# A change to a kernel

A Trainium2 kernel in Tile. Each change is traced through the code before it is run; then its result is given, and at the end why.

## The inputs

From the reference program:

~~~python
D_MODEL = 2048
BATCH = 1
SEQ = 256
DEPTH = 1
CTX_LEN = 256
GRID_W = 64
Q_BLOCK = 128
ROPE_THETA = 10000.0
EPS = 1e-6
ADA_CHUNKS = 6
A_HEADS = 16
A_KV_HEADS = 4
A_HEAD_DIM = 128
B_HEADS = 8
B_HEAD_DIM = 64
B_V_DIM = 2 * B_HEAD_DIM
A_Q = A_HEADS * A_HEAD_DIM
A_KV = A_KV_HEADS * A_HEAD_DIM
B_QK = B_HEADS * 2 * B_HEAD_DIM
B_V = B_HEADS * B_V_DIM
KV_WIDTH = 2 * A_KV + B_QK + B_V
IN_WIDTH = KV_WIDTH + A_Q + B_QK + 2 * D_MODEL
D_FF = -(-8 * D_MODEL // (3 * 256)) * 256
kernel_name = "hybrid_gqa_diffattn_prefix_dit_block"
_drawn_inputs = setup_inputs
def setup_inputs(seed: int = 0) -> dict:
    key = jax.random.key(seed)
    ks = jax.random.split(key, 24)
    f32 = jnp.float32
    L = DEPTH
    def w(k, shape, fan_in, s=1.0):
        return jax.random.normal(k, shape, f32) * (s * fan_in ** -0.5)
    def gain(k, shape):
        return 1.0 + 0.05 * jax.random.normal(k, shape, f32)
    return {
        'x': jax.random.normal(ks[0], (BATCH, SEQ, D_MODEL), f32),
        'c': jax.random.normal(ks[1], (BATCH, D_MODEL), f32),
        'ctx': jax.random.normal(ks[2], (BATCH, CTX_LEN, D_MODEL), f32),
        'c_ctx': jax.random.normal(ks[3], (D_MODEL,), f32),
        'w_ada': w(ks[4], (L, D_MODEL, ADA_CHUNKS * D_MODEL), D_MODEL, 0.5),
        'b_ada': 0.02 * jax.random.normal(ks[5], (L, ADA_CHUNKS * D_MODEL), f32),
        'norm1_g': gain(ks[6], (L, D_MODEL)),
        'w_in': w(ks[7], (L, D_MODEL, IN_WIDTH), D_MODEL),
        'q_norm_a': gain(ks[8], (L, A_HEAD_DIM)),
        'k_norm_a': gain(ks[9], (L, A_HEAD_DIM)),
        'q_norm_b': gain(ks[10], (L, B_HEAD_DIM)),
        'k_norm_b': gain(ks[11], (L, B_HEAD_DIM)),
        'lam_q1': 0.1 * jax.random.normal(ks[12], (L, B_HEAD_DIM), f32),
        'lam_k1': 0.1 * jax.random.normal(ks[13], (L, B_HEAD_DIM), f32),
        'lam_q2': 0.1 * jax.random.normal(ks[14], (L, B_HEAD_DIM), f32),
        'lam_k2': 0.1 * jax.random.normal(ks[15], (L, B_HEAD_DIM), f32),
        'subln_g': gain(ks[16], (L, B_V_DIM)),
        'w_br_a': w(ks[17], (L, A_Q, D_MODEL), A_Q),
        'w_br_b': w(ks[18], (L, B_V, D_MODEL), B_V),
        'w_out': w(ks[19], (L, D_MODEL, D_MODEL), D_MODEL),
        'norm2_g': gain(ks[20], (L, D_MODEL)),
        'w_ff_gate': w(ks[21], (L, D_MODEL, D_FF), D_MODEL),
        'w_ff_up': w(ks[22], (L, D_MODEL, D_FF), D_MODEL),
        'w_ff_down': w(ks[23], (L, D_FF, D_MODEL), D_FF),
    }
def setup_inputs(seed=0):
    import zlib
    import numpy as np
    out = dict(_drawn_inputs(seed))
    spreads = {}
    factors = {'norm1_g': 8.0,
     'q_norm_a': 8.0,
     'k_norm_a': 8.0,
     'q_norm_b': 8.0,
     'k_norm_b': 8.0,
     'lam_q1': 8.0,
     'lam_k1': 4.166,
     'lam_q2': 64.0,
     'lam_k2': 8.0,
     'subln_g': 7.505,
     'norm2_g': 3.681}
    for name, (base, spread) in spreads.items():
        noise = np.random.default_rng([zlib.crc32(name.encode()), seed]).standard_normal(out[name].shape)
        drawn = base * np.exp(spread * noise) if base else spread * noise
        out[name] = __import__('jax').numpy.asarray(drawn.astype(out[name].dtype))
    for name, factor in factors.items():
        out[name] = (out[name] * factor).astype(out[name].dtype)
    return out
~~~

## The kernel

This version passes the check below.

~~~python
import math
from contextlib import ExitStack
import numpy as np
import concourse.bass as bass
import concourse.tile as tile
from concourse import mybir
from concourse._compat import with_exitstack
from concourse.masks import make_identity
F32 = mybir.dt.float32
F32R = mybir.dt.float32r
AF = mybir.ActivationFunctionType
ALU = mybir.AluOpType
AX = mybir.AxisListType
P = 128
D = 2048
NKT = D // P
SEQ = 256
CTX = 256
GRID_W = 64
ROPE_THETA = 10000.0
EPS = 1e-6
AH, AKV, AD = 16, 4, 128
BH, BD, BV = 8, 64, 128
KVW = 3072
QA0 = KVW
QB0 = KVW + 2048
GA0 = KVW + 3072
GB0 = GA0 + 2048
DFF = 5632
LAM_INIT = 0.8 - 0.6 * math.exp(-0.3 * 0)
CG = 512
WK = 2
WRAW = 7
BIG = 15
WHI = 3
WLO = 3
TURN = 3
BK = 1000
@with_exitstack
def hybrid_block(ctx: ExitStack, tc: tile.TileContext, t: dict, out: bass.AP):
    nc = tc.nc
    big = ctx.enter_context(tc.tile_pool(name="big", bufs=BIG))
    wp = ctx.enter_context(tc.tile_pool(name="wp", bufs=3))
    tab = ctx.enter_context(tc.tile_pool(name="tab", bufs=1))
    scr = ctx.enter_context(tc.tile_pool(name="scr", bufs=2))
    sm = ctx.enter_context(tc.tile_pool(name="sm", bufs=4))
    dram = ctx.enter_context(tc.tile_pool(name="dram", bufs=1, space=bass.MemoryType.DRAM))
    psum = ctx.enter_context(tc.tile_pool(name="psum", bufs=2, space=bass.MemoryType.PSUM))
    def big_tile(name, dt=F32):
        return big.tile([P, 2048], dt, tag="big", name=name)
    def mm_ps(name="mm"):
        return psum.tile([P, CG], F32, tag="mm", bufs=4, name=name)
    def tp_ps(name="tp"):
        return psum.tile([P, CG], F32, tag="tp", bufs=2, name=name)
    def s_ps(name="s"):
        return psum.tile([P, CG], F32, tag="s", bufs=2, name=name)
    def scratch(name, n=CG, dt=F32, tag="scr", bufs=3):
        return scr.tile([P, n], dt, tag=tag, bufs=bufs, name=name)
    def small(name, n):
        return sm.tile([P, n], F32, tag=f"sm{n}", name=name)
    ident = tab.tile([P, P], F32, name="ident")
    make_identity(nc, ident)
    neghalf = tab.tile([P, 8], F32, name="neghalf")
    nc.gpsimd.memset(neghalf, -0.5)
    ones = tab.tile([P, 32], F32, name="ones")
    nc.gpsimd.memset(ones, 1.0)
    cst = scratch("cst", CG, tag="sq", bufs=2).rearrange("p (k m) -> p k m", m=32)
    nc.gpsimd.memset(cst, 0.0)
    cin = scratch("cin", P)
    nc.sync.dma_start(out=cin[0:16, :], in_=t["c"].rearrange("b (k p) -> (b k) p", p=P))
    nc.sync.dma_start(out=cin[16:32, :], in_=t["c_ctx"].rearrange("(k p) -> k p", p=P))
    tok_in = [big_tile(f"tok{q}").rearrange("p (i c) -> p i c", i=4) for q in range(4)]
    def load_tokens(src, i0):
        for q in range(4):
            nc.sync.dma_start(out=tok_in[q][:, i0:i0 + 2, :],
                              in_=src[0, :, q * CG:(q + 1) * CG].rearrange("(i p) c -> p i c", p=P))
    load_tokens(t["x"], 2)
    vec = scratch("vec", P)[0:64, :]
    nc.sync.dma_start(out=vec[0:32, :], in_=t["b_ada"][:, 0:2 * D].rearrange("l (k p) -> (l k) p", p=P))
    nc.sync.dma_start(out=vec[32:48, :], in_=t["norm1_g"].rearrange("l (k p) -> (l k) p", p=P))
    nc.sync.dma_start(out=vec[48:64, :], in_=t["norm2_g"].rearrange("l (k p) -> (l k) p", p=P))
    ce = scratch("ce", P)[0:32, :]
    cin = cin[0:32, :]
    nc.scalar.activation(out=ce, in_=cin, func=AF.Exp, scale=-1.0)
    nc.vector.tensor_scalar(out=ce, in0=ce, scalar1=1.0, scalar2=None, op0=ALU.add)
    nc.vector.reciprocal(out=ce, in_=ce)
    nc.vector.tensor_tensor(out=ce, in0=ce, in1=cin, op=ALU.mult)
    cps = tp_ps("cps")
    nc.tensor.transpose(out=cps[:, 0:32], in_=ce, identity=ident[0:32, 0:32])
    sc = tab.tile([P, 2, NKT], F32, name="sc")
    nc.vector.tensor_copy(out=sc, in_=cps[:, 0:32].rearrange("p (w k) -> p w k", w=2))
    nc.vector.tensor_copy(out=cst[:, :, 0:2], in_=sc.rearrange("p w k -> p k w"))
    vps = tp_ps("vps")
    nc.tensor.transpose(out=vps[:, 0:64], in_=vec, identity=ident[0:64, 0:64])
    vt = tab.tile([P, 64], F32, name="vt")
    nc.vector.tensor_copy(out=vt, in_=vps[:, 0:64])
    bada = vt[:, 0:32]
    g1 = vt[:, 32:48]
    g2 = vt[:, 48:64]
    last_pow = []
    def rstd_of(ss, n, dim, name):
        r = small(name, n)
        nc.vector.tensor_scalar(out=r, in0=ss, scalar1=1.0 / dim, scalar2=EPS, op0=ALU.mult, op1=ALU.add)
        last_pow.append(nc.gpsimd.tensor_tensor(out=r, in0=r, in1=neghalf[:, 0:n], op=ALU.pow))
        return r
    def row_norm(i, on_act):
        ssq = small("ss_part", 4)
        for q in range(4):
            xt = tok_in[q][:, i, :]
            junk = scratch("junk")
            if on_act:
                nc.scalar.activation(out=junk, in_=xt, func=AF.Square, accum_out=ssq[:, q:q + 1])
            else:
                nc.vector.scalar_tensor_tensor(out=junk, in0=xt, scalar=1.0, in1=xt, op0=ALU.mult, op1=ALU.mult,
                                               accum_out=ssq[:, q:q + 1])
        ss = small("ss_row", 1)
        nc.vector.tensor_reduce(out=ss, in_=ssq, axis=AX.X, op=ALU.add)
        r = rstd_of(ss, 1, D, "rstd_row")
        for q in range(4):
            xt = tok_in[q][:, i, :]
            nc.vector.tensor_scalar(out=xt, in0=xt, scalar1=r, scalar2=None, op0=ALU.mult)
    def small_loads():
        def to_all(dst, nm):
            nc.gpsimd.dma_start(out=dst, in_=t[nm].partition_broadcast(P).rearrange("p l d -> p (l d)"))
        lamv = scratch("lamv", 4 * BD, tag="p", bufs=4).rearrange("p (i c) -> p i c", i=4)
        for i, nm in enumerate(("lam_q1", "lam_q2", "lam_k1", "lam_k2")):
            to_all(lamv[:, i, :], nm)
        gsub = tab.tile([P, BV], F32, name="gsub")
        to_all(gsub, "subln_g")
        gains, cosin = {}, {}
        for br, hd, tag in (("a", AD, "sq"), ("b", BD, "nr")):
            cosin[br] = scratch("cs", 2 * hd, tag="p", bufs=4).rearrange("p (i w c) -> p i w c", i=2, w=2)
            nc.gpsimd.dma_start(out=cosin[br], in_=t[f"rope_{br}"].rearrange("(i p) w c -> p i w c", p=P))
            gains["k" + br] = tab.tile([P, hd], F32, name=f"g_k{br}") if br == "a" else scratch("gk", hd, tag="on", bufs=1)
            gains["q" + br] = scratch("gq", hd, tag=tag, bufs=2)
            for qk in ("q", "k"):
                to_all(gains[qk + br], f"{qk}_norm_{br}")
        return lamv, gsub, gains, cosin
    rope = {}
    neglam = tab.tile([P, 1], F32, name="neglam")
    def tables():
        for br, hd in (("a", AD), ("b", BD)):
            half = hd // 2
            for qk in ("q", "k"):
                g, tb = gains[qk + br], tab.tile([P, 2, 2, hd], F32, name=f"rp_{qk}{br}")
                for i in range(2):
                    for w in range(2):
                        for h in range(2):
                            nc.gpsimd.tensor_tensor(out=tb[:, i, w, h * half:(h + 1) * half], in0=cosin[br][:, i, w, :],
                                                    in1=g[:, h * half:(h + 1) * half], op=ALU.mult)
                rope[qk + br] = tb
        nc.vector.tensor_scalar(out=gsub, in0=gsub, scalar1=1.0 - LAM_INIT, scalar2=None, op0=ALU.mult)
        nc.vector.tensor_tensor(out=lamv[:, 0:2, :], in0=lamv[:, 0:2, :], in1=lamv[:, 2:4, :], op=ALU.mult)
        lam = small("lam", 2)
        nc.vector.tensor_reduce(out=lam, in_=lamv[:, 0:2, :], axis=AX.X, op=ALU.add)
        nc.scalar.activation(out=lam, in_=lam, func=AF.Exp)
        nc.vector.tensor_tensor(out=neglam, in0=lam[:, 1:2], in1=lam[:, 0:1], op=ALU.subtract)
        nc.vector.tensor_scalar(out=neglam, in0=neglam, scalar1=-LAM_INIT, scalar2=None, op0=ALU.add)
    def load_w(src, r0, c0, nk=WK):
        raw = wp.tile([P, WK, CG], F32, tag="wraw", bufs=WRAW, name="wraw")
        nc.sync.dma_start(out=raw[:, 0:nk], in_=src[r0:r0 + nk * P, c0:c0 + CG].rearrange("(k p) c -> p k c", p=P))
        hi = wp.tile([P, WK, CG], F32R, tag="whi", bufs=WHI, name="whi")
        lo = wp.tile([P, WK, CG], F32R, tag="wlo", bufs=WLO, name="wlo")
        nc.scalar.copy(out=hi[:, 0:nk], in_=raw[:, 0:nk])
        nc.vector.tensor_tensor(out=lo[:, 0:nk], in0=raw[:, 0:nk], in1=hi[:, 0:nk].bitcast(F32), op=ALU.subtract)
        return hi, lo
    def mm3(ps, ah, al, wh, wl, first, last):
        nc.tensor.matmul(ps, lhsT=ah, rhs=wh, start=first, stop=False)
        nc.tensor.matmul(ps, lhsT=ah, rhs=wl, start=False, stop=False)
        nc.tensor.matmul(ps, lhsT=al, rhs=wh, start=False, stop=last)
    def split(hi, lo, src):
        nc.scalar.copy(out=hi, in_=src)
        nc.vector.tensor_tensor(out=lo, in0=src, in1=hi.bitcast(F32), op=ALU.subtract)
    class Parts:
        def __init__(self, name, nkt):
            self.name, self.nkt, self.tiles = name, nkt, {}
        def tile4(self, g):
            if g not in self.tiles:
                self.tiles[g] = big_tile(f"{self.name}{g}", F32R).rearrange("p (h k c) -> p h k c", h=2, c=SEQ)
            return self.tiles[g]
        def at(self, kt, c0=0, n=SEQ):
            v = self.tile4(kt // 4)
            return v[:, 0, kt % 4, c0:c0 + n], v[:, 1, kt % 4, c0:c0 + n]
        def four(self, g, c0=0, n=SEQ):
            v = self.tile4(g)
            return v[:, 0, :, c0:c0 + n], v[:, 1, :, c0:c0 + n]
    w_in = t["w_in"][0]
    w_ada = t["w_ada"][0]
    xT = Parts("xT", NKT)
    acc = {}
    for nm, n in (("ka", 1), ("va", 1), ("kb", 2), ("vb", 2)):
        acc[nm] = [big_tile(f"{nm}{i}") for i in range(n)]
    kv_of = [("ka", 0), ("va", 0), ("kb", 0), ("kb", 1), ("vb", 0), ("vb", 1)]
    def ada_cond(k0, nk):
        ncol = nk * P
        kk = 2 * CG // ncol
        mod = []
        for part in range(2):
            aps = s_ps("ada")
            for q in range(0, NKT, kk):
                wt = wp.tile([P, 2 * CG], F32, tag="wraw", bufs=WRAW, name="wada").rearrange("p (k c) -> p k c", c=ncol)
                nc.sync.dma_start(
                    out=wt, in_=w_ada[q * P:(q + kk) * P, part * D + k0 * P: part * D + k0 * P + ncol].rearrange("(k p) c -> p k c", p=P))
                for j in range(kk):
                    g = (q + j) % 4
                    nc.tensor.matmul(aps[32 * g:32 * g + 32, 0:ncol], lhsT=cst[:, q + j, :], rhs=wt[:, j, :],
                                     start=(q + j < 4), stop=(q + j >= NKT - 4))
                if q + kk == NKT:
                    asb = scratch("asb")
                    nc.scalar.copy(out=asb[:, 0:ncol], in_=aps[:, 0:ncol])
                    atp = tp_ps("atp")
                    for j in range(nk):
                        nc.tensor.transpose(out=atp[:, j * P:(j + 1) * P], in_=asb[:, j * P:(j + 1) * P], identity=ident)
                    m = small(f"mod{part}", 8)
                    mv = m[:, 0:2 * nk].rearrange("p (j w) -> p j w", w=2)
                    nc.vector.tensor_reduce(
                        out=mv, in_=atp[:, 0:ncol].rearrange("p (j g m) -> p j m g", g=4, m=32)[:, :, 0:2, :],
                        axis=AX.X, op=ALU.add)
                    nc.vector.tensor_tensor(out=mv, in0=mv,
                                            in1=bada[:, part * NKT + k0: part * NKT + k0 + nk].unsqueeze(2).to_broadcast([P, nk, 2]), op=ALU.add)
                    mod.append(mv)
                yield None
        shift, scale = mod
        nc.vector.scalar_tensor_tensor(out=scale, in0=scale, scalar=1.0,
                                       in1=g1[:, k0:k0 + nk].unsqueeze(2).to_broadcast([P, nk, 2]), op0=ALU.add, op1=ALU.mult)
        cond_of[k0] = (shift, scale)
    cond_of = {}
    cT_of = {}
    def modulated(k0, nk):
        shift, scale = cond_of[k0]
        cT = big_tile("cT", F32R).rearrange("p (h k c) -> p h k c", h=2, c=CTX)
        cT_of[k0] = cT
        for w in range(2):
            for j in range(0, nk, 2):
                tp = tp_ps("xtp")
                hx = scratch("hx")
                m = min(2, nk - j)
                for jj in range(m):
                    kt = k0 + j + jj
                    for i in range(2):
                        c0 = (2 * jj + i) * P
                        nc.tensor.transpose(out=tp[:, c0:c0 + P], identity=ident,
                                            in_=tok_in[kt // 4][:, i + 2 - 2 * w, (kt % 4) * P:(kt % 4 + 1) * P])
                    sl = slice(jj * SEQ, (jj + 1) * SEQ)
                    s_c, b_c = scale[:, j + jj, w:w + 1], shift[:, j + jj, w:w + 1]
                    if jj == 0:
                        nc.vector.tensor_scalar(out=hx[:, sl], in0=tp[:, sl], scalar1=s_c, scalar2=b_c, op0=ALU.mult, op1=ALU.add)
                    else:
                        nc.scalar.activation(out=hx[:, sl], in_=tp[:, sl], func=AF.Identity, scale=s_c, bias=b_c)
                kt = k0 + j
                v, k = (xT.tile4(kt // 4), kt % 4) if w == 0 else (cT, j)
                split(v[:, 0, k:k + m, :], v[:, 1, k:k + m, :], hx[:, 0:m * SEQ].rearrange("p (k c) -> p k c", k=m))
                yield None
    banks = [0]
    def kv_group(si, k0, nk, cg, ws=()):
        nm, idx = kv_of[cg]
        cT = cT_of[k0]
        toks = (2, 3, 0, 1)
        ps = {}
        for tok in toks:
            banks[0] += 1
            ps[tok] = s_ps("mm_s") if banks[0] % BK == 0 else mm_ps()
        order = [(j, tok) for j in range(nk) for tok in toks]
        if ws:
            order.sort(key=lambda e: e[1] < 2)
        wt = {i: w for i, w in enumerate(ws)}
        for n, (j, tok) in enumerate(order):
            if j // WK not in wt:
                wt[j // WK] = load_w(w_in, (k0 + j) * P, cg * CG, min(WK, nk))
            wh, wl = wt[j // WK]
            if tok >= 2:
                ah, al = xT.at(k0 + j, (tok - 2) * P, P)
            else:
                ah, al = cT[:, 0, j, tok * P:(tok + 1) * P], cT[:, 1, j, tok * P:(tok + 1) * P]
            mm3(ps[tok], ah, al, wh[:, j % WK], wl[:, j % WK], j == 0, j == nk - 1)
            if (n + 1) % (2 * nk if ws else 8) == 0 and n + 1 < len(order):
                yield None
        for tok in toks:
            dst = acc[nm][idx][:, tok * CG:(tok + 1) * CG]
            if si == 0:
                nc.scalar.copy(out=dst, in_=ps[tok])
            else:
                nc.vector.tensor_tensor(out=dst, in0=ps[tok], in1=dst, op=ALU.add)
        yield None
    def ada_sum(chunk):
        a = big_tile(f"ada{chunk}")
        nc.gpsimd.memset(a, 0.0)
        nc.gpsimd.dma_start(out=a[0:1, :], in_=t["b_ada"][:, chunk * D:(chunk + 1) * D])
        return a
    def ada_pieces(a, chunk):
        for kt, hf in [(kt, hf) for kt in range(NKT) for hf in range(2)]:
            wt = wp.tile([P, 1024], F32, tag="wraw", bufs=WRAW, name="wada2")
            nc.sync.dma_start(out=wt, in_=w_ada[kt * P:(kt + 1) * P, chunk * D + hf * 1024: chunk * D + (hf + 1) * 1024])
            nc.vector.scalar_tensor_tensor(out=a[:, hf * 1024:(hf + 1) * 1024], in0=wt, scalar=sc[:, 0, kt:kt + 1],
                                           in1=a[:, hf * 1024:(hf + 1) * 1024], op0=ALU.mult, op1=ALU.add)
            yield None
    def ada_gather(a):
        ps = s_ps("adac")
        for g in range(4):
            nc.tensor.matmul(ps[32 * g:32 * g + 32, :], lhsT=ones, rhs=a[:, g * CG:(g + 1) * CG], start=True, stop=True)
        sb = scratch("adac_sb")
        nc.scalar.copy(out=sb, in_=ps)
        return sb
    row_d = dram.tile([2, 4, CG], F32, name="row_d")
    def ada_row(a, i):
        sb = ada_gather(a)
        nc.gpsimd.dma_start(out=row_d[i], in_=sb.rearrange("(g m) c -> g m c", m=32)[:, 0, :])
    def ada_everywhere(name, i):
        a = big_tile(name)
        nc.gpsimd.dma_start(out=a, in_=row_d[i].rearrange("(l g) c -> l (g c)", l=1).partition_broadcast(P).rearrange("p l d -> p (l d)"))
        return a
    def ada_cols(a, dst):
        sb = ada_gather(a)
        tp = tp_ps("adac_tp")
        for j in range(4):
            nc.tensor.transpose(out=tp[:, j * P:(j + 1) * P], in_=sb[:, j * P:(j + 1) * P], identity=ident)
        nc.vector.tensor_copy(out=dst.rearrange("p (g j) -> p j g", g=4),
                              in_=tp.rearrange("p (j g m) -> p j g m", j=4, g=4)[:, :, :, 0])
    def norm_rope(src, br, qk, tok, with_rstd):
        hd = AD if br == "a" else BD
        nh = CG // hd
        half = hd // 2
        sq = scratch("sq", tag="sq", bufs=2)
        nc.scalar.activation(out=sq, in_=src, func=AF.Square)
        ss = small("ss", nh)
        nc.vector.tensor_reduce(out=ss, in_=sq.rearrange("p (h d) -> p h d", d=hd), axis=AX.X, op=ALU.add)
        r = rstd_of(ss, nh, hd, "rstd")
        s3 = src.rearrange("p (h d) -> p h d", d=hd)
        o = scratch("nr", tag="nr", bufs=2)
        o3 = o.rearrange("p (h d) -> p h d", d=hd)
        if tok is None:
            nc.vector.tensor_tensor(out=o3, in0=s3, in1=gains["k" + br].unsqueeze(1).to_broadcast([P, nh, hd]), op=ALU.mult)
        else:
            tb = rope[qk + br]
            nc.vector.tensor_tensor(out=o3, in0=s3, in1=tb[:, tok, 0, :].unsqueeze(1).to_broadcast([P, nh, hd]), op=ALU.mult)
            b3 = sq.rearrange("p (h d) -> p h d", d=hd)
            nc.vector.tensor_tensor(out=b3, in0=s3, in1=tb[:, tok, 1, :].unsqueeze(1).to_broadcast([P, nh, hd]), op=ALU.mult)
            nc.gpsimd.tensor_tensor(out=o3[:, :, 0:half], in0=o3[:, :, 0:half], in1=b3[:, :, half:hd], op=ALU.subtract)
            nc.gpsimd.tensor_tensor(out=o3[:, :, half:hd], in0=o3[:, :, half:hd], in1=b3[:, :, 0:half], op=ALU.add)
        if with_rstd:
            nc.vector.tensor_tensor(out=o3, in0=o3, in1=r.unsqueeze(2).to_broadcast([P, nh, hd]), op=ALU.mult)
        return o, r
    kT = {}
    def keys(br, idx):
        kT[br, idx] = [big_tile(f"k{br}T{idx}", F32R).rearrange("p (h k) -> p h k", h=4) for _ in range(2)]
        held = None
        for tok in (0, 1, 2, 3, None):
            if tok is not None:
                o, _ = norm_rope(acc["k" + br][idx][:, tok * CG:(tok + 1) * CG], br, "k", None if tok < 2 else tok - 2, True)
            if held:
                h_o, h_tok = held
                tp = tp_ps("ktp")
                for h in range(4):
                    nc.tensor.transpose(out=tp[:, h * P:(h + 1) * P], in_=h_o[:, h * P:(h + 1) * P], identity=ident)
                dst = [k[:, :, h_tok * P:(h_tok + 1) * P] for k in kT[br, idx]]
                src = tp.rearrange("p (h q) -> p h q", h=4)
                split(*dst, src)
            held = None if tok is None else (o, tok)
            yield None
    v_a = []
    def values_a():
        va = acc["va"][0]
        hi, lo = big_tile("vah", F32R), big_tile("val", F32R)
        v_a.extend(v.rearrange("p (t c) -> p t c", c=CG) for v in (hi, lo))
        for tok in range(4):
            sl = slice(tok * CG, (tok + 1) * CG)
            split(hi[:, sl], lo[:, sl], va[:, sl])
            yield None
    def keys_a():
        yield from keys("a", 0)
        yield from values_a()
    def take(gen, n):
        for _ in range(n):
            if next(gen, gen) is gen:
                return
    def drain(gen):
        for _ in gen:
            pass
    s2 = tab.tile([P, NKT], F32, name="s2")
    b2 = tab.tile([P, NKT], F32, name="b2")
    def ada_later():
        for chunk in (3, 4, 2):
            a = ada_sum(chunk)
            yield from ada_pieces(a, chunk)
            if chunk == 2:
                ada_row(a, 0)
            elif chunk == 3:
                ada_cols(a, b2)
            elif chunk == 4:
                ada_cols(a, s2)
                nc.vector.scalar_tensor_tensor(out=s2, in0=s2, scalar=1.0, in1=g2, op0=ALU.add, op1=ALU.mult)
    late = []
    def after(n, fn):
        late.append([n, fn])
    def tick():
        for e in list(late):
            e[0] -= 1
            if e[0] <= 0:
                late.remove(e)
                e[1]()
    def flush():
        while late:
            late.pop(0)[1]()
    PER = (2, 3, 4, 2, 2, 0)
    steps = [(0, 1), (1, 1), (2, 2), (4, 4), (8, 4), (12, 4)]
    for i in (2, 3):
        row_norm(i, True)
    drain(ada_cond(*steps[0]))
    ws0 = [load_w(w_in, 0, 2 * CG, steps[0][1])]
    load_tokens(t["ctx"], 0)
    mod = modulated(*steps[0])
    next(mod)
    group0 = kv_group(0, *steps[0], 2, ws0)
    next(group0)
    for i in (0, 1):
        row_norm(i, i == 0)
    drain(mod)
    later = ada_later()
    later_keys = iter(())
    for si, (k0, nk) in enumerate(steps):
        last = si == len(steps) - 1
        nxt = iter(()) if last else ada_cond(*steps[si + 1])
        mod = iter(()) if last else modulated(*steps[si + 1])
        if si == 2:
            with tc.issue_after(last_pow[3].ins):
                lamv, gsub, gains, cosin = small_loads()
        if si == 4:
            tables()
        if last:
            later_keys = keys("b", 0)
        for n, cg in enumerate((2, 3, 0, 4, 5, 1)):
            for _ in group0 if si == n == 0 else kv_group(si, k0, nk, cg):
                take(nxt, PER[si])
                if si == 3 and n >= 4:
                    take(later, 2)
                elif si > 3:
                    take(later, 1)
                if last and n > 0:
                    take(later_keys, 1)
            if n >= 4:
                drain(nxt)
                take(mod, 2)
        drain(mod)
    def project(src, hl, nkt, c0, evac, kt0=0, side=None, head=1, tail=1):
        ps = [mm_ps() for _ in range(2)]
        nt = nkt // WK
        order = [(i, tk) for i in range(nt) for tk in range(2)]
        order[:2 * head] = [(i, tk) for tk in range(2) for i in range(head)]
        order[-2 * tail:] = [(i, tk) for tk in range(2) for i in range(nt - tail, nt)]
        wt = {}
        for n, (i, tk) in enumerate(order):
            if i not in wt:
                wt[i] = load_w(src, i * WK * P, c0)
            wh, wl = wt[i]
            for j in range(WK):
                k = i * WK + j
                ah, al = hl.at(kt0 + k, tk * P, P)
                mm3(ps[tk], ah, al, wh[:, j], wl[:, j], k == 0, k == nkt - 1)
            if i == nt - 1 and (tail > 1 or tk == 1):
                for x in ([tk] if tail > 1 else range(2)):
                    evac(x, ps[x])
            if n % 2:
                tick()
                if side:
                    side()
                yield None
    oT = Parts("oT", AH + BH)
    o_tiles = {}
    def o_raw(h, n=1):
        if h // 8 not in o_tiles:
            o_tiles[h // 8] = big_tile(f"o{h // 8}")
        return o_tiles[h // 8][:, h % 8 * SEQ:(h % 8 + n) * SEQ]
    def o_parts(g):
        hi, lo = oT.four(g)
        split(hi, lo, o_raw(g * 4, 4).rearrange("p (k c) -> p k c", k=4))
    def softmax(sp, scl):
        mx = small("mx", 1)
        nc.vector.reduce_max(out=mx, in_=sp, axis=AX.X)
        nc.vector.tensor_scalar(out=mx, in0=mx, scalar1=scl, scalar2=-1.0, op0=ALU.mult, op1=ALU.mult)
        p = scratch("p", tag="p", bufs=4)
        rs = small("rs", 1)
        nc.scalar.activation(out=p, in_=sp, func=AF.Exp, scale=scl, bias=mx, accum_out=rs)
        nc.vector.reciprocal(out=rs, in_=rs)
        return p, rs
    def q_evac(qT, rq, br):
        def f(tk, ps):
            o, r = norm_rope(ps, br, "q", tk, False)
            hd = AD if br == "a" else BD
            nc.vector.tensor_scalar(out=rq[tk], in0=r, scalar1=hd ** -0.5, scalar2=None, op0=ALU.mult)
            def turn():
                tp = tp_ps("qtp")
                for h in range(4):
                    nc.tensor.transpose(out=tp[:, h * P:(h + 1) * P], in_=o[:, h * P:(h + 1) * P], identity=ident)
                src = tp.rearrange("p (h q) -> p h q", h=4)
                split(qT[:, 0, :, tk * P:(tk + 1) * P], qT[:, 1, :, tk * P:(tk + 1) * P], src)
            after(4 + tk, turn)
        return f
    q_of = {}
    def q_group(br, grp):
        qT = big_tile("qT", F32R).rearrange("p (h k c) -> p h k c", h=2, c=SEQ)
        rq = [sm.tile([P, 8], F32, tag="rq", bufs=4, name="rq") for _ in range(2)]
        if br == "a":
            rq = [r[:, 0:4] for r in rq]
        q_of[br, grp] = (qT, rq)
        return project(w_in, xT, NKT, (QA0 if br == "a" else QB0) + grp * CG, q_evac(qT, rq, br), side=side_work)
    def front(br, u):
        grp, hh = unit(br, u)
        qT, rq = q_of[br, grp]
        pr = []
        if br == "a":
            for i in range(2):
                sp = s_ps()
                kh, kl = [k[:, grp, :] for k in kT["a", 0]]
                qh, ql = [qT[:, x, hh, i * P:(i + 1) * P] for x in range(2)]
                mm3(sp, qh, ql, kh, kl, True, True)
                p, rs = softmax(sp, rq[i][:, hh:hh + 1])
                nc.scalar.mul(out=p, in_=p, mul=rs)
                pr.append(p)
            return pr
        tk = u % 2
        sps = [s_ps() for _ in range(2)]
        for n, (x, y) in enumerate(((0, 0), (0, 1), (1, 0))):
            for i in range(2):
                rows = slice(i * BD, (i + 1) * BD)
                nc.tensor.matmul(sps[i], lhsT=qT[rows, x, hh, tk * P:(tk + 1) * P], rhs=kT["b", grp][y][rows, hh, :],
                                 start=(n == 0), stop=(n == 2))
        for i in range(2):
            pr.append(softmax(sps[i], rq[tk][:, 2 * hh + i:2 * hh + i + 1]))
        (p0, r0), (p1, r1) = pr
        nc.vector.tensor_tensor(out=r1, in0=r1, in1=neglam, op=ALU.mult)
        nc.scalar.mul(out=p1, in_=p1, mul=r1)
        nc.vector.scalar_tensor_tensor(out=p0, in0=p0, scalar=r0, in1=p1, op0=ALU.mult, op1=ALU.add)
        return [p0]
    on_of = {}
    def back(br, u, pr):
        grp, hh = unit(br, u)
        if br == "a":
            pT = big_tile("pT", F32R).rearrange("p (h k c) -> p h k c", h=2, c=SEQ)
        else:
            pT = scratch("pT", tag="pTb", bufs=2).rearrange("p (k c) -> p k c", k=4)
        for i, p in enumerate(pr):
            tp = tp_ps("ptp")
            for kt in range(4):
                nc.tensor.transpose(out=tp[:, kt * P:(kt + 1) * P], in_=p[:, kt * P:(kt + 1) * P], identity=ident)
            src = tp.rearrange("p (k q) -> p k q", k=4)
            if br == "a":
                split(pT[:, 0, :, i * P:(i + 1) * P], pT[:, 1, :, i * P:(i + 1) * P], src)
            else:
                nc.scalar.copy(out=pT, in_=src)
        yield None
        op = s_ps("o")
        if br == "a":
            for kt in range(4):
                vh, vl = [v[:, kt, grp * AD:(grp + 1) * AD] for v in v_a]
                mm3(op[:, 0:SEQ], vh, vl, pT[:, 0, kt, :], pT[:, 1, kt, :], kt == 0, kt == 3)
            nc.scalar.copy(out=o_raw(grp * 4 + hh), in_=op[:, 0:SEQ])
            return
        vb = acc["vb"][grp].rearrange("p (t c) -> p t c", c=CG)
        tk = u % 2
        if tk == 0:
            on_of[grp, hh] = scr.tile([P, 2, BV], F32, tag="on", bufs=1, name="on")
        on = on_of[grp, hh]
        for kt in range(4):
            nc.tensor.matmul(op[:, 0:BV], lhsT=pT[:, kt, :], rhs=vb[:, kt, hh * BV:(hh + 1) * BV], start=(kt == 0), stop=(kt == 3))
        junk = scratch("junk_o", tag="sq", bufs=2)
        ss = small("sso", 1)
        nc.scalar.activation(out=junk[:, 0:BV], in_=op[:, 0:BV], func=AF.Square, accum_out=ss)
        r = rstd_of(ss, 1, BV, "rstdo")
        nc.vector.scalar_tensor_tensor(out=on[:, tk, :], in0=op[:, 0:BV], scalar=r, in1=gsub, op0=ALU.mult, op1=ALU.mult)
        if tk == 1:
            yield None
            tp = tp_ps("otp")
            for i in range(2):
                nc.tensor.transpose(out=tp[:, i * P:(i + 1) * P], in_=on[:, i, :], identity=ident)
            nc.scalar.copy(out=o_raw(AH + grp * 4 + hh), in_=tp[:, 0:SEQ])
    def unit(br, u):
        return (u // 4, u % 4) if br == "a" else (u // 8, u // 2 % 4)
    gate_d = dram.tile([2, 2, P, D], F32, name="gate_d")
    def gate_evac(w, cg):
        def f(tk, ps):
            g = scratch("gate")
            nc.scalar.copy(out=g, in_=ps)
            nc.gpsimd.dma_start(out=gate_d[w, tk, :, cg * CG:(cg + 1) * CG], in_=g)
        return f
    turns = [0]
    chores = [later_keys]
    def side_work():
        turns[0] += 1
        if turns[0] % 2:
            take(later, 1)
        take(chores[-1], 1)
    q_order = [("b", g) for g in range(2)] + [("a", g) for g in range(4)]
    gates = [(w, cg) for w in range(2) for cg in range(4)]
    units = [("b", u) for u in range(16)] + [("a", u) for u in range(16)]
    done, ready, started = set(), set(), []
    def filler():
        while len(started) < len(q_order) or gates:
            if len(started) < len(q_order) and len(started) - len(done) < 2:
                q = q_order[len(started)]
                started.append(q)
                for _ in q_group(*q):
                    pieces[0] += 1
                    yield None
                after(6, lambda q=q: ready.add(q))
            else:
                w, cg = gates.pop(0)
                for _ in project(w_in, xT, NKT, (GA0, GB0)[w] + cg * CG, gate_evac(w, cg), side=side_work):
                    pieces[0] += 1
                    yield None
    pieces = [0]
    all_pieces = (len(q_order) + len(gates)) * (NKT // WK)
    fill = filler()
    work = []
    def on():
        for w in list(work):
            if next(w, w) is w:
                work.remove(w)
    for n, (br, u) in enumerate(units):
        q = (br, unit(br, u)[0])
        if n == 8:
            for _ in keys("b", 1):
                on()
                take(fill, 1)
            while work:
                on()
            chores.append(keys_a())
        if n == 16:
            drain(chores[-1])
        while q not in ready:
            take(fill, 1)
        share = (all_pieces - pieces[0]) / (len(units) - n)
        goal = pieces[0] + share
        pr = front(br, u)
        if n + 1 == len(units) or (units[n + 1][0], unit(*units[n + 1])[0]) != q:
            done.add(q)
        on()
        take(fill, 2)
        on()
        while pieces[0] + 0.5 < goal and next(fill, fill) is not fill:
            pass
        work.append(back(br, u, pr))
    drain(fill)
    w_bra, w_brb, w_out = t["w_br_a"][0], t["w_br_b"][0], t["w_out"][0]
    mT = Parts("mT", NKT)
    for cg in range(4):
        m = [scratch(f"m{tk}") for tk in range(2)]
        gs = {}
        def load_gates(w):
            for tk in range(2):
                g = scratch("gin", tag="p", bufs=4)
                nc.gpsimd.dma_start(out=g, in_=gate_d[w, tk, :, cg * CG:(cg + 1) * CG])
                nc.scalar.activation(out=g, in_=g, func=AF.Sigmoid)
                gs[w, tk] = g
        def gated(w):
            def f(tk, ps):
                g = gs[w, tk]
                if w == 1:
                    nc.vector.tensor_tensor(out=m[tk], in0=ps, in1=g, op=ALU.mult)
                else:
                    nc.vector.tensor_tensor(out=g, in0=ps, in1=g, op=ALU.mult)
                    nc.vector.tensor_tensor(out=m[tk], in0=m[tk], in1=g, op=ALU.add)
                    after(2 + tk, turn(tk))
            return f
        def turn(tk, cg=cg, m=m):
            def f():
                tp = tp_ps("mtp")
                for j in range(4):
                    nc.tensor.transpose(out=tp[:, j * P:(j + 1) * P], in_=m[tk][:, j * P:(j + 1) * P], identity=ident)
                hi, lo = mT.four(cg, tk * P, P)
                split(hi, lo, tp.rearrange("p (h q) -> p h q", h=4))
            return f
        if cg == 0:
            o_parts(4)
            o_parts(5)
        load_gates(1)
        for k, _ in enumerate(project(w_brb, oT, BH, cg * CG, gated(1), kt0=AH)):
            take(later, k % 2)
            if cg == 0:
                for w in list(work):
                    if next(w, w) is w:
                        work.remove(w)
                if k > 0:
                    o_parts(k - 1)
        if cg == 0:
            assert not work
            o_parts(3)
        load_gates(0)
        for k, _ in enumerate(project(w_bra, oT, AH, cg * CG, gated(0))):
            take(later, k % 2)
    drain(later)
    a2 = ada_everywhere("a2", 0)
    xn = [big_tile(f"xn{i}") for i in range(2)]
    ssx_all = tab.tile([P, 8], F32, name="ssx")
    ssx = [ssx_all[:, 0:4], ssx_all[:, 4:8]]
    x2_d = dram.tile([2, P, D], F32, name="x2_d")
    def out_evac(cg):
        def f(tk, ps):
            xr = scratch("xr", tag="p", bufs=4)
            nc.gpsimd.dma_start(out=xr, in_=t["x"][0, tk * P:(tk + 1) * P, cg * CG:(cg + 1) * CG])
            y = xn[tk][:, cg * CG:(cg + 1) * CG]
            nc.vector.tensor_tensor(out=y, in0=ps, in1=a2[:, cg * CG:(cg + 1) * CG], op=ALU.mult)
            nc.vector.tensor_tensor(out=y, in0=y, in1=xr, op=ALU.add)
            junk = scratch("junk_x")
            nc.scalar.activation(out=junk, in_=y, func=AF.Square, accum_out=ssx[tk][:, cg:cg + 1])
            nc.gpsimd.dma_start(out=x2_d[tk, :, cg * CG:(cg + 1) * CG], in_=y)
        return f
    for cg in range(4):
        drain(project(w_out, mT, NKT, cg * CG, out_evac(cg), tail=TURN if cg == 3 else 1))
    hT = Parts("hT", NKT)
    def norm2(tk):
        ss = small("ssx_s", 1)
        nc.vector.tensor_reduce(out=ss, in_=ssx[tk], axis=AX.X, op=ALU.add)
        r = rstd_of(ss, 1, D, "rstd2")
        for q in range(4):
            y = xn[tk][:, q * CG:(q + 1) * CG]
            nc.vector.tensor_scalar(out=y, in0=y, scalar1=r, scalar2=None, op0=ALU.mult)
            tp = tp_ps("htp")
            for j in range(4):
                nc.tensor.transpose(out=tp[:, j * P:(j + 1) * P], in_=y[:, j * P:(j + 1) * P], identity=ident)
            hx = scratch("h2")
            for j in range(4):
                kt = q * 4 + j
                sl = slice(j * P, (j + 1) * P)
                if j % 2:
                    nc.scalar.activation(out=hx[:, sl], in_=tp[:, sl], func=AF.Identity, scale=s2[:, kt:kt + 1], bias=b2[:, kt:kt + 1])
                else:
                    nc.vector.tensor_scalar(out=hx[:, sl], in0=tp[:, sl], scalar1=s2[:, kt:kt + 1], scalar2=b2[:, kt:kt + 1], op0=ALU.mult, op1=ALU.add)
            hi, lo = hT.four(q, tk * P, P)
            split(hi, lo, hx.rearrange("p (h q) -> p h q", h=4))
    w_g, w_u, w_d = t["w_ff_gate"][0], t["w_ff_up"][0], t["w_ff_down"][0]
    NFT = DFF // P
    fT = Parts("fT", NFT)
    a5 = ada_sum(5)
    a5_gen = ada_pieces(a5, 5)
    for cg in range(DFF // CG):
        act = [scratch(f"act{tk}") for tk in range(2)]
        def g_evac(tk, ps):
            nc.scalar.activation(out=act[tk], in_=ps, func=AF.Silu)
        def u_evac(tk, ps):
            nc.vector.tensor_tensor(out=act[tk], in0=ps, in1=act[tk], op=ALU.mult)
            after(2 + tk, turn(tk))
        def turn(tk, cg=cg, act=act):
            def f():
                tp = tp_ps("ftp")
                for j in range(4):
                    nc.tensor.transpose(out=tp[:, j * P:(j + 1) * P], in_=act[tk][:, j * P:(j + 1) * P], identity=ident)
                hi, lo = fT.four(cg, tk * P, P)
                split(hi, lo, tp.rearrange("p (h q) -> p h q", h=4))
            return f
        gate_gen = project(w_g, hT, NKT, cg * CG, g_evac, head=TURN if cg == 0 else 1)
        if cg == 0:
            norm2(0)
            next(gate_gen)
            norm2(1)
        drain(gate_gen)
        take(a5_gen, 2)
        for _ in project(w_u, hT, NKT, cg * CG, u_evac):
            pass
        take(a5_gen, 2)
    drain(a5_gen)
    ada_row(a5, 1)
    a5 = ada_everywhere("a5", 1)
    for cg in range(4):
        def d_evac(tk, ps):
            xr = scratch("xr2", tag="p", bufs=4)
            nc.gpsimd.dma_start(out=xr, in_=x2_d[tk, :, cg * CG:(cg + 1) * CG])
            y = scratch("y")
            nc.vector.tensor_tensor(out=y, in0=ps, in1=a5[:, cg * CG:(cg + 1) * CG], op=ALU.mult)
            nc.vector.tensor_tensor(out=y, in0=y, in1=xr, op=ALU.add)
            (nc.sync if cg == 3 else nc.gpsimd).dma_start(out=out[0, tk * P:(tk + 1) * P, cg * CG:(cg + 1) * CG], in_=y)
        drain(project(w_d, fT, NFT, cg * CG, d_evac, tail=TURN if cg == 3 else 1))
_INS = ["x", "c", "ctx", "c_ctx", "w_ada", "b_ada", "norm1_g", "w_in", "q_norm_a", "k_norm_a", "q_norm_b", "k_norm_b",
        "lam_q1", "lam_k1", "lam_q2", "lam_k2", "subln_g", "w_br_a", "w_br_b", "w_out", "norm2_g",
        "w_ff_gate", "w_ff_up", "w_ff_down"]
def _rope_table(head_dim):
    n = head_dim // 4
    f = (np.float32(ROPE_THETA) ** (-np.arange(n, dtype=np.float32) / np.float32(n))).astype(np.float32)
    rows = SEQ // GRID_W
    row = np.repeat(np.arange(rows, dtype=np.float32), GRID_W)
    col = np.tile(np.arange(GRID_W, dtype=np.float32), rows)
    ang = np.concatenate([row[:, None] * f, col[:, None] * f], axis=-1).astype(np.float32)
    return np.stack([np.cos(ang), np.sin(ang)], axis=1).astype(np.float32)
def kernel(**inputs):
    import concourse.bacc as bacc
    from concourse.bass_utils import run_bass_kernel_spmd
    nc = bacc.Bacc("TRN2", target_bir_lowering=False, num_devices=1)
    arrays, t = {}, {}
    given = {n: np.ascontiguousarray(inputs[n]) for n in _INS}
    given["rope_a"] = _rope_table(AD)
    given["rope_b"] = _rope_table(BD)
    for name, a in given.items():
        arrays[f"in_{name}_dram"] = a
        t[name] = nc.dram_tensor(f"in_{name}_dram", a.shape, mybir.dt.from_np(a.dtype), kind="ExternalInput").ap()
    out = nc.dram_tensor("out_0_dram", (1, SEQ, D), F32, kind="ExternalOutput").ap()
    with tile.TileContext(nc) as tc:
        hybrid_block(tc, t, out)
    r = run_bass_kernel_spmd(nc, [arrays], core_ids=[0])
    return r.results[0]["out_0_dram"]
~~~

## The check

Each version is built for the chip and then run in the instruction-level simulator with its race detector on. The run must end, and the outputs must be finite and agree with the reference within bounds. A version can fail by a data race, a semaphore race, a deadlock, NaN or inf, wrong values, a read of memory that it has not written, or a refusal by the build. The simulator fills memory that was never written with NaN and refuses most reads of bytes that still belong to an earlier tile. Tile gives a tile its slot at its first write; tiles of one tag take their slots in the order in which the code first writes them, while other ready work may be reordered; a deadlock over slots is found when the kernel is built. The race detector takes semaphore waits and drains, with what follows from them, as order. Queue order serves between TensorE's matmuls and transposes, except in the row-tile case below; on another engine it does not order a compute instruction's write after an earlier compute instruction's read, whatever the distance. It also counts as data races, when nothing orders them, two engines on one PSUM bank and 32-partition quadrant, reads included; two matmuls from different row tiles of one tiling mode into one bank and quadrant; and two Pool instructions in which different Q7 cores both read or both write the same 16 partitions, the cores being counted from each operand's start partition. A wait on an engine's compute instruction covers its earlier compute instructions. Most reads of SBUF or PSUM bytes last written under another tensor's name are refused, padding included.

## Change 1, to the kernel above

~~~diff
--- before.py
+++ after.py
@@ -35,6 +35,7 @@
 WHI = 3
 WLO = 3
 TURN = 3
+TURN2 = 6
 BK = 1000
 @with_exitstack
 def hybrid_block(ctx: ExitStack, tc: tile.TileContext, t: dict, out: bass.AP):
@@ -98,9 +99,9 @@
     g1 = vt[:, 32:48]
     g2 = vt[:, 48:64]
     last_pow = []
-    def rstd_of(ss, n, dim, name):
+    def rstd_of(ss, n, dim, name, by=1.0):
         r = small(name, n)
-        nc.vector.tensor_scalar(out=r, in0=ss, scalar1=1.0 / dim, scalar2=EPS, op0=ALU.mult, op1=ALU.add)
+        nc.vector.tensor_scalar(out=r, in0=ss, scalar1=by / dim, scalar2=EPS * by, op0=ALU.mult, op1=ALU.add)
         last_pow.append(nc.gpsimd.tensor_tensor(out=r, in0=r, in1=neghalf[:, 0:n], op=ALU.pow))
         return r
     def row_norm(i, on_act):
@@ -156,11 +157,15 @@
         nc.scalar.activation(out=lam, in_=lam, func=AF.Exp)
         nc.vector.tensor_tensor(out=neglam, in0=lam[:, 1:2], in1=lam[:, 0:1], op=ALU.subtract)
         nc.vector.tensor_scalar(out=neglam, in0=neglam, scalar1=-LAM_INIT, scalar2=None, op0=ALU.add)
-    def load_w(src, r0, c0, nk=WK):
+    def load_w(src, r0, c0, nk=WK, in_big=False):
         raw = wp.tile([P, WK, CG], F32, tag="wraw", bufs=WRAW, name="wraw")
         nc.sync.dma_start(out=raw[:, 0:nk], in_=src[r0:r0 + nk * P, c0:c0 + CG].rearrange("(k p) c -> p k c", p=P))
-        hi = wp.tile([P, WK, CG], F32R, tag="whi", bufs=WHI, name="whi")
-        lo = wp.tile([P, WK, CG], F32R, tag="wlo", bufs=WLO, name="wlo")
+        if in_big:
+            both = big_tile("wbig", F32R).rearrange("p (h k c) -> p h k c", h=2, c=CG)
+            hi, lo = both[:, 0], both[:, 1]
+        else:
+            hi = wp.tile([P, WK, CG], F32R, tag="whi", bufs=WHI, name="whi")
+            lo = wp.tile([P, WK, CG], F32R, tag="wlo", bufs=WLO, name="wlo")
         nc.scalar.copy(out=hi[:, 0:nk], in_=raw[:, 0:nk])
         nc.vector.tensor_tensor(out=lo[:, 0:nk], in0=raw[:, 0:nk], in1=hi[:, 0:nk].bitcast(F32), op=ALU.subtract)
         return hi, lo
@@ -260,7 +265,7 @@
         for tok in toks:
             banks[0] += 1
             ps[tok] = s_ps("mm_s") if banks[0] % BK == 0 else mm_ps()
-        order = [(j, tok) for j in range(nk) for tok in toks]
+        order = [(j, tok) for jj in range(0, nk, WK) for tok in toks for j in range(jj, min(jj + WK, nk))]
         if ws:
             order.sort(key=lambda e: e[1] < 2)
         wt = {i: w for i, w in enumerate(ws)}
@@ -273,14 +278,14 @@
             else:
                 ah, al = cT[:, 0, j, tok * P:(tok + 1) * P], cT[:, 1, j, tok * P:(tok + 1) * P]
             mm3(ps[tok], ah, al, wh[:, j % WK], wl[:, j % WK], j == 0, j == nk - 1)
+            if j == nk - 1:
+                dst = acc[nm][idx][:, tok * CG:(tok + 1) * CG]
+                if si == 0:
+                    nc.scalar.copy(out=dst, in_=ps[tok])
+                else:
+                    nc.vector.tensor_tensor(out=dst, in0=ps[tok], in1=dst, op=ALU.add)
             if (n + 1) % (2 * nk if ws else 8) == 0 and n + 1 < len(order):
                 yield None
-        for tok in toks:
-            dst = acc[nm][idx][:, tok * CG:(tok + 1) * CG]
-            if si == 0:
-                nc.scalar.copy(out=dst, in_=ps[tok])
-            else:
-                nc.vector.tensor_tensor(out=dst, in0=ps[tok], in1=dst, op=ALU.add)
         yield None
     def ada_sum(chunk):
         a = big_tile(f"ada{chunk}")
@@ -316,7 +321,7 @@
             nc.tensor.transpose(out=tp[:, j * P:(j + 1) * P], in_=sb[:, j * P:(j + 1) * P], identity=ident)
         nc.vector.tensor_copy(out=dst.rearrange("p (g j) -> p j g", g=4),
                               in_=tp.rearrange("p (j g m) -> p j g m", j=4, g=4)[:, :, :, 0])
-    def norm_rope(src, br, qk, tok, with_rstd):
+    def norm_rope(src, br, qk, tok):
         hd = AD if br == "a" else BD
         nh = CG // hd
         half = hd // 2
@@ -324,7 +329,7 @@
         nc.scalar.activation(out=sq, in_=src, func=AF.Square)
         ss = small("ss", nh)
         nc.vector.tensor_reduce(out=ss, in_=sq.rearrange("p (h d) -> p h d", d=hd), axis=AX.X, op=ALU.add)
-        r = rstd_of(ss, nh, hd, "rstd")
+        r = rstd_of(ss, nh, hd, "rstd", hd if qk == "q" else 1.0)
         s3 = src.rearrange("p (h d) -> p h d", d=hd)
         o = scratch("nr", tag="nr", bufs=2)
         o3 = o.rearrange("p (h d) -> p h d", d=hd)
@@ -337,16 +342,15 @@
             nc.vector.tensor_tensor(out=b3, in0=s3, in1=tb[:, tok, 1, :].unsqueeze(1).to_broadcast([P, nh, hd]), op=ALU.mult)
             nc.gpsimd.tensor_tensor(out=o3[:, :, 0:half], in0=o3[:, :, 0:half], in1=b3[:, :, half:hd], op=ALU.subtract)
             nc.gpsimd.tensor_tensor(out=o3[:, :, half:hd], in0=o3[:, :, half:hd], in1=b3[:, :, 0:half], op=ALU.add)
-        if with_rstd:
-            nc.vector.tensor_tensor(out=o3, in0=o3, in1=r.unsqueeze(2).to_broadcast([P, nh, hd]), op=ALU.mult)
-        return o, r
+        (nc.vector if qk == "k" else nc.gpsimd).tensor_tensor(out=o3, in0=o3, in1=r.unsqueeze(2).to_broadcast([P, nh, hd]), op=ALU.mult)
+        return o
     kT = {}
     def keys(br, idx):
         kT[br, idx] = [big_tile(f"k{br}T{idx}", F32R).rearrange("p (h k) -> p h k", h=4) for _ in range(2)]
         held = None
         for tok in (0, 1, 2, 3, None):
             if tok is not None:
-                o, _ = norm_rope(acc["k" + br][idx][:, tok * CG:(tok + 1) * CG], br, "k", None if tok < 2 else tok - 2, True)
+                o = norm_rope(acc["k" + br][idx][:, tok * CG:(tok + 1) * CG], br, "k", None if tok < 2 else tok - 2)
             if held:
                 h_o, h_tok = held
                 tp = tp_ps("ktp")
@@ -450,7 +454,7 @@
         wt = {}
         for n, (i, tk) in enumerate(order):
             if i not in wt:
-                wt[i] = load_w(src, i * WK * P, c0)
+                wt[i] = load_w(src, i * WK * P, c0, in_big=WHI <= i < head or nt - tail <= i < nt - WHI)
             wh, wl = wt[i]
             for j in range(WK):
                 k = i * WK + j
@@ -473,20 +477,17 @@
     def o_parts(g):
         hi, lo = oT.four(g)
         split(hi, lo, o_raw(g * 4, 4).rearrange("p (k c) -> p k c", k=4))
-    def softmax(sp, scl):
+    def softmax(sp):
         mx = small("mx", 1)
-        nc.vector.reduce_max(out=mx, in_=sp, axis=AX.X)
-        nc.vector.tensor_scalar(out=mx, in0=mx, scalar1=scl, scalar2=-1.0, op0=ALU.mult, op1=ALU.mult)
+        nc.vector.tensor_reduce(out=mx, in_=sp, axis=AX.X, op=ALU.max, negate=True)
         p = scratch("p", tag="p", bufs=4)
         rs = small("rs", 1)
-        nc.scalar.activation(out=p, in_=sp, func=AF.Exp, scale=scl, bias=mx, accum_out=rs)
+        nc.scalar.activation(out=p, in_=sp, func=AF.Exp, bias=mx, accum_out=rs)
         nc.vector.reciprocal(out=rs, in_=rs)
         return p, rs
-    def q_evac(qT, rq, br):
+    def q_evac(qT, br):
         def f(tk, ps):
-            o, r = norm_rope(ps, br, "q", tk, False)
-            hd = AD if br == "a" else BD
-            nc.vector.tensor_scalar(out=rq[tk], in0=r, scalar1=hd ** -0.5, scalar2=None, op0=ALU.mult)
+            o = norm_rope(ps, br, "q", tk)
             def turn():
                 tp = tp_ps("qtp")
                 for h in range(4):
@@ -498,14 +499,11 @@
     q_of = {}
     def q_group(br, grp):
         qT = big_tile("qT", F32R).rearrange("p (h k c) -> p h k c", h=2, c=SEQ)
-        rq = [sm.tile([P, 8], F32, tag="rq", bufs=4, name="rq") for _ in range(2)]
-        if br == "a":
-            rq = [r[:, 0:4] for r in rq]
-        q_of[br, grp] = (qT, rq)
-        return project(w_in, xT, NKT, (QA0 if br == "a" else QB0) + grp * CG, q_evac(qT, rq, br), side=side_work)
+        q_of[br, grp] = qT
+        return project(w_in, xT, NKT, (QA0 if br == "a" else QB0) + grp * CG, q_evac(qT, br), side=side_work)
     def front(br, u):
         grp, hh = unit(br, u)
-        qT, rq = q_of[br, grp]
+        qT = q_of[br, grp]
         pr = []
         if br == "a":
             for i in range(2):
@@ -513,7 +511,7 @@
                 kh, kl = [k[:, grp, :] for k in kT["a", 0]]
                 qh, ql = [qT[:, x, hh, i * P:(i + 1) * P] for x in range(2)]
                 mm3(sp, qh, ql, kh, kl, True, True)
-                p, rs = softmax(sp, rq[i][:, hh:hh + 1])
+                p, rs = softmax(sp)
                 nc.scalar.mul(out=p, in_=p, mul=rs)
                 pr.append(p)
             return pr
@@ -525,7 +523,7 @@
                 nc.tensor.matmul(sps[i], lhsT=qT[rows, x, hh, tk * P:(tk + 1) * P], rhs=kT["b", grp][y][rows, hh, :],
                                  start=(n == 0), stop=(n == 2))
         for i in range(2):
-            pr.append(softmax(sps[i], rq[tk][:, 2 * hh + i:2 * hh + i + 1]))
+            pr.append(softmax(sps[i]))
         (p0, r0), (p1, r1) = pr
         nc.vector.tensor_tensor(out=r1, in0=r1, in1=neglam, op=ALU.mult)
         nc.scalar.mul(out=p1, in_=p1, mul=r1)
@@ -548,7 +546,7 @@
             else:
                 nc.scalar.copy(out=pT, in_=src)
         yield None
-        op = s_ps("o")
+        op = tp_ps("o")
         if br == "a":
             for kt in range(4):
                 vh, vl = [v[:, kt, grp * AD:(grp + 1) * AD] for v in v_a]
@@ -620,7 +618,7 @@
         if n == 8:
             for _ in keys("b", 1):
                 on()
-                take(fill, 1)
+                take(fill, 2)
             while work:
                 on()
             chores.append(keys_a())
@@ -705,7 +703,7 @@
             nc.gpsimd.dma_start(out=x2_d[tk, :, cg * CG:(cg + 1) * CG], in_=y)
         return f
     for cg in range(4):
-        drain(project(w_out, mT, NKT, cg * CG, out_evac(cg), tail=TURN if cg == 3 else 1))
+        drain(project(w_out, mT, NKT, cg * CG, out_evac(cg), tail=TURN2 if cg == 3 else 1))
     hT = Parts("hT", NKT)
     def norm2(tk):
         ss = small("ssx_s", 1)
@@ -747,10 +745,10 @@
                 hi, lo = fT.four(cg, tk * P, P)
                 split(hi, lo, tp.rearrange("p (h q) -> p h q", h=4))
             return f
-        gate_gen = project(w_g, hT, NKT, cg * CG, g_evac, head=TURN if cg == 0 else 1)
+        gate_gen = project(w_g, hT, NKT, cg * CG, g_evac, head=TURN2 if cg == 0 else 1)
         if cg == 0:
             norm2(0)
-            next(gate_gen)
+            take(gate_gen, TURN2 // 2)
             norm2(1)
         drain(gate_gen)
         take(a5_gen, 2)
~~~

### Trace

1. Hunks in order.
- `TURN2 = 6`: new constant.
- `rstd_of`: factor `by` on both scalars.
- `load_w`: `in_big` puts hi and lo in one "big" tile, F32R, [P,2,2,512].
- `kv_group`: new `order`; evacuation of `ps[tok]` moves into the loop.
- `norm_rope`: `by=hd` for q; the multiply by `r` is always done, on GpSimd for q.
- `keys`: call signature.
- `project`: `in_big` by index.
- `softmax`: `tensor_reduce` max with `negate=True`; no scale.
- `q_evac`, `q_group`, `front`: tag "rq" removed.
- `back`: `op` moves from tag "s" to tag "tp".
- n == 8: `take(fill, 2)`.
- `w_out` cg 3 gets tail 6; `w_g` cg 0 gets head 6 and `take(gate_gen, 3)`.

2. Scale. With `by=hd`: r = (ss + EPS·hd)^-0.5 = hd^-0.5·(ss/hd + EPS)^-0.5, which equals the old `rq`. It now multiplies q before the transpose, so scores arrive scaled. `mx` = −max(sp), the argument of Exp is ≤ 0, and the sum is ≥ 1, so `reciprocal` is finite. Scores in PSUM get smaller, not larger, and the hi/lo split keeps the relative precision. Is `negate` an accepted argument, and applied to the output? The Trainium skill does not say. With negation of the output the values match.

3. GpSimd multiply. `o3` is scratch "nr" and `r` is tag sm4 or sm8, both SBUF; the PSUM source `s3` is read only by ScalarE and VectorE. Its Pool neighbours are the `pow` into `r`, the subtract into `o3[:, :, 0:half]` and the add into `o3[:, :, half:hd]`. Is there a Q7 hazard? The Trainium skill, GPSIMD Engine Reference, says core k serves partitions 16k to 16k+15 and that only cross-core reads lose order. All operands start at partition 0 with 128 partitions, so each core touches only its own rows. The read after write on `o3` and `r` is a tile dependency, for which Tile emits the semaphore. `r` is released inside `norm_rope`.

4. `kv_group` order. nk=1: (0,2),(0,3),(0,0),(0,1). nk=4: (0,2),(1,2),(0,3),(1,3),(0,0),(1,0),(0,1),(1,1), then the same with j=2,3. Each token has its own "mm" bank (4 of 4), with `start` at j=0 and `stop` at j=nk−1. `load_w` first fires at j=0 and j=2, the correct row offsets. Yields stay at n+1=8 and the end. Evacuation follows each token's last `mm3` and writes a disjoint 512-column slice of `acc`.

5. `group0`. `next(group0)` runs tokens 2, 3 and now their copies into `acc["kb"][0]`, the first write of that tile, before `cT` is written. Can it get a "big" slot? Live: tok0–3, xT0, so kb0 is the 6th of 15. `cT_of[0]` is set by `next(mod)` earlier; tokens 0, 1 are traced after `drain(mod)`, which writes `cT`. No read precedes its write.

6. `w_out`, cg 3: nt=8, tail=6. Order: (0,0),(0,1),(1,0),(1,1), then i=2..7 for tk 0, then for tk 1. `in_big`: `3 <= i < 1` is false; `2 <= i < 5` gives i=2,3,4. i=5,6,7 take whi/wlo, 3 slots each; i=0 and 1 are released after their tk 1 matmuls, which come earlier. "big" live: mT 4, a2, xn 2, wbig 3 = 10; oT is dead after `w_bra`. The last mT turns are traced by ticks in cg 0, unchanged.

7. `w_g`, cg 0: head=6, tail=1. Order: i=0..5 tk 0, i=0..5 tk 1, (6,0),(6,1),(7,0),(7,1). `in_big`: i=3,4,5; `7 <= i < 5` is empty. `take(gate_gen, 3)` runs n=0..5, all tk 0, reading hT columns 0:128, written by `norm2(0)` for all four groups. tk 1 starts at n=6, after `norm2(1)`. whi slots: i=0,1,2 are held until n=6..8; i=6 needs a slot at n=12. Does an `a5_gen` piece hold "wraw" in between? It is taken only after `drain(gate_gen)`. "big" live: xn 2, hT 4, a5, wbig 3 = 10, plus leftovers from step 6 that release without waiting on these. At the peak later: fT 11 + hT 4 + a5 would be 16, but fT10 is first written by a turn ticked in the `w_d` projection, after hT is dead; that code is unchanged.

8. Defaults. head=tail=1: `nt-1 <= i < nt-3` is empty. `w_d` with tail=3, nt=22: `19 <= i < 19` is empty. The view `both[:, 0]` is [P,2,512], and `wh[:, j]` is a contiguous 512-column F32R operand. Both halves are fully written (nk=2) under the name "wbig" before the matmuls read them.

9. `op` on "tp" (2 slots). Branch b sequence: ptp is freed by the copy to `pT`; after the yield, `op` is written and read at once by Square, then by the `scalar_tensor_tensor`, with `r` ordering the ScalarE read before the VectorE read. otp comes one stage later. Does `op` stay live across a yield? No, its last read is traced before `yield None`. The write to `on` (tag "on", 1 slot) waits for the previous head's otp transposes. Trace order: back(u=1) is appended, then in unit 2 the two `on()` calls run stages 1 and 2; in unit 3 the first `on()` runs otp of u=1 and stage 1 of u=2; the second runs `op` of u=2. otp is therefore traced before the `op` that waits for `on`. Branch a: both ptp tiles are freed by `split` before `op`. `start=(kt == 0)` clears the bank bits after transposes.

10. n == 8, `take(fill, 2)`, five times, 10 pieces. State: `started` = b0, b1, then at `done={b0}` a0 may start. `done.add(b0)` occurs at n=7 before `take(fill, 2)`, and the goal at n=7 is in the mid 30s of 112 pieces (16 before unit 0 plus ticks, about 3 per unit), so a0 starts around then. "nr" has 2 slots, shared between held keys and q outputs waiting `4 + tk` ticks. Suspicion: a q evacuation of a0 falls inside `keys("b", 1)`, so that keys' `o`, q tk 0 and q tk 1 need three slots.

11. Counting pieces. Units wait for b0 ready: 8 pieces, then 6 ticks of b1: 14 pieces. share = 98/32 ≈ 3.06; each unit ends at pieces ≥ goal−0.5, adding 3: 17, 20, … 38 after n=7. Pieces 17–24, 25–32 are gates; n=6 ends at 35, n=7 at 38, in gate 3 (33–40). At n=8: tok 0 writes o0, pieces 39, 40; tok 1 writes o1, transposes o0, pieces 41, 42 start a0; tok 2 → 44; tok 3 writes o3, transposes o2, → 46; None transposes o3, then pieces 47, 48. a0's evacuation is at piece 48, after o3 is released. Both "nr" slots are free, so the suspicion closes.

12. After that, `keys_a` starts as a chore at piece 49. `started − done` = 3 − 1 = 2, so a gate runs. q outputs hold both "nr" slots; the evacuation precedes the tick of piece 48, so tk 0 turns at piece 51 and tk 1 at 52. Unit 8 takes pieces 49–50 at least, and `side_work` calls `keys_a`: piece 49 allocates a key `o` (tok 0) in "nr", piece 50 allocates tok 1 and traces the ktp transposes of tok 0. These wait for q's slot, which needs the qtp transposes traced at piece 51. ktp and qtp share tag "tp", first written in code order: ktp (piece 50) must be written before qtp (piece 51). ktp needs key o(tok 0), which needs an "nr" slot, which needs qtp tk 0. That is a cycle.

13. Recount against the old code. With `take(fill, 1)`, n=8 ended at piece 43; `keys_a` ran at 44–48, its last `o` transposed at 48, with q tk 1 waiting only on earlier work. The old code closes; the new one shifts by five pieces into the conflict. `ready` for b1 was set long before, so no extra pieces intervene. The count of 14: `after(6)` is registered when b1 starts, six ticks give pieces 9–14.

14. Weighing. Steps 2–9 close, with `negate` left open. Step 12 is a slot cycle between "nr" and "tp", certain on every schedule given first writes in code order, and would be found at build. It depends on the hand count of pieces; a refusal of `negate` would come earlier but nothing printed supports it. The forecast is a deadlock.

Verdict before the run: it deadlocks (chance of passing: 17 in 100).

### Result

The version deadlocked.

~~~text
DeadlockException: Deadlock detected!
Tile nr_4402 (needed by I-4403, InstTensorTensor from kernel.py::337) is waiting for a slot of tag 'nr' (without tag= or offset=, a tile's tag is its name) of pool 'scr' (bufs=2); all of that tag's slots are held by nr_4328, nr_4341.
Tile rstd_4547 (needed by I-4548, InstTensorScalarPtr from kernel.py::104) is waiting for a slot of tag 'sm4' of pool 'sm' (bufs=4); all of that tag's slots are held by rstd_4399, rstd_4427, rstd_4472, ss_4545.
Tile s_4742 (needed by I-4744, InstMatmult from kernel.py::523) is waiting for a slot of tag 's' (without tag= or offset=, a tile's tag is its name) of pool 'psum' (bufs=2); all of that tag's slots are held by s_4626, s_4627.
Tile wraw_5525 (needed by I-5526, InstDMACopy from kernel.py::162) is waiting for a slot of tag 'wraw' (without tag= or offset=, a tile's tag is its name) of pool 'wp' (bufs=7); all of that tag's slots are held by wada2_5043, wada2_5125, wada2_5176, wada2_5249, wada2_5339, wada2_5431, wada2_5485.
If the tiles on a line above must be live at the same time, raise bufs= for their tag or give some of them another tag.
  line 793, in kernel: with tile.TileContext(nc) as tc:
~~~

## Trying a fix

Steps 11 and 12 found it. `nr_4328` and `nr_4341` are a0's two q outputs, and `nr_4402`, wanted at line 337, is `keys_a`'s first key, whose ktp precedes the qtp transposes that free them. The queued turns must be traced before `keys_a` becomes a chore.

~~~diff
--- before.py
+++ after.py
@@ -622,4 +622,5 @@
             while work:
                 on()
+            flush()
             chores.append(keys_a())
         if n == 16:
~~~

After piece 48 `late` holds only a0's two turns, so `flush()` traces both qtp sets first and later ktp tiles depend only on earlier work. The risk is tag "big": qT of a0 makes 13 live, kaT fills all 15. `val` must then wait for `ada4`, released at piece 65 by work that needs neither `vah` nor `val`. That closes by count, though a miscount of one big tile would deadlock again, and a value fault may still be hidden. Chance of passing: 80 in 100.

The patched version passed the check.

The run confirms that tracing a0's two turns before `keys_a` removes the slot cycle, and that no second deadlock or value fault lay behind it; the patched version was not run on a chip. It does not prove the forecast's count of the tag "big". The patch cures the fault and keeps every hunk. It gives up the tick delay before a0's transposes. Going back to `take(fill, 1)` is another place, which was not run and would take back that hunk.

## Why change 1 failed

The deciding rule is the one stated with the check: tiles of one tag are first written in the order of the code. A consumer that would free a slot therefore cannot pass an earlier-traced tile of its own tag, even when that tile waits for this very slot.

Before the change, `take(fill, 1)` ended the n == 8 block at piece 43, so the five key steps of `keys_a` ran at 44–48. Every "nr" tile of a branch a key was then first written ahead of a0's q outputs, and every `ktp` of branch a was traced ahead of a0's `qtp`, so no key waited for a slot that a q output held.

On a chip. The build stops while the instructions are being ordered, so no program exists and nothing reaches a chip.

The trace in hindsight. Step 12 decided it, on step 11's count, and both recount correctly (14, 38, a0 at 41–48, turns at 51 and 52).

Step 10: "16 before unit 0" is 14, and the "mid 30s" goal at n=7 is 38.08; step 11 corrected the count.

Step 13: "q tk 1 waiting only on earlier work" is false. It needs the slot of key tok 3, freed by a `ktp` traced after the evacuation in piece 48; that `ktp` precedes `qtp` and needs nothing from q, which closes the old code.

Step 2 left `negate` open: the patched version keeps it and passes, so the build accepts it and the values agree.

To carry over. When a change alters how fast interleaved generators advance, recount at which step each holder of a shared small tag is written and released. For a release deferred by `after`, check whether a later allocator's own consumer comes ahead of it in another tag's first-write order.
